# A change to a kernel

A Trainium2 kernel in raw Bass. Each change is traced through the code before it is run; then its result is given, and at the end why.

## The inputs

From the reference program:

~~~python
D_MODEL = 1024
BATCH = 1
SEQ = 256
DEPTH = 1
GDN_HEADS = 8
GDN_DK = 128
GDN_DV = 128
GDN_CONV = 4
CHUNK = 64
SC_WIDTH = D_MODEL
SC_CONV = 3
D_FF_RAW = (8 * D_MODEL + 2) // 3
D_FF = (D_FF_RAW + 255) // 256 * 256
EPS = 1e-6
N_MOD = 6
QK_W = GDN_HEADS * GDN_DK
V_W = GDN_HEADS * GDN_DV
QKV_W = 2 * QK_W + V_W
Q_OFF = 0
K_OFF = Q_OFF + QK_W
V_OFF = K_OFF + QK_W
Z_OFF = V_OFF + V_W
A_OFF = Z_OFF + V_W
BETA_OFF = A_OFF + GDN_HEADS
SCB_OFF = BETA_OFF + GDN_HEADS
SCC_OFF = SCB_OFF + SC_WIDTH
SCX_OFF = SCC_OFF + SC_WIDTH
GA_OFF = SCX_OFF + SC_WIDTH
GB_OFF = GA_OFF + D_MODEL
IN_COLS = GB_OFF + D_MODEL
N_HEADS = 16
HEAD_DIM = D_MODEL // N_HEADS
D_FF_2 = ((8 * D_MODEL // 3 + 255) // 256) * 256
CONV_WIDTH = 3
N_MIXERS = 2
MOBA_BLOCK = 256
MOBA_TOPK = 3
MOBA_QCHUNK = 32
SB_QBLOCK = 128
REL_BUCKETS = 32
REL_MAX_DIST = 128
NORM_EPS = 1e-6
NEG = -1e30
_drawn_inputs = setup_inputs
def setup_inputs(seed=0):
    out = dict(first_inputs(seed))
    for name, value in second_inputs(seed + 1).items():
        if name != "x":
            out[name + "_2"] = value
    return out
def setup_inputs(seed=0):
    import zlib
    import numpy as np
    out = dict(_drawn_inputs(seed))
    spreads = {}
    factors = {'norm1_w': 6.663,
     'gdn_a_log': 2.777,
     'gdn_norm_w': 8.0,
     'norm2_w': 8.0,
     'normf_w': 2.704,
     'attn_norm_2': 6.297,
     'ffn_norm_2': 4.148,
     'conv_b_2': 4.265,
     'final_norm_2': 2.905}
    for name, (base, spread) in spreads.items():
        noise = np.random.default_rng([zlib.crc32(name.encode()), seed]).standard_normal(out[name].shape)
        drawn = base * np.exp(spread * noise) if base else spread * noise
        out[name] = jnp.asarray(drawn.astype(out[name].dtype))
    for name, factor in factors.items():
        out[name] = (out[name] * factor).astype(out[name].dtype)
    return out
~~~

## The kernel

This version passes the check below. Parts that the changes do not touch are left out, as marked.

~~~python
from contextlib import ExitStack
import numpy as np
import concourse.bass as bass
from concourse import mybir
F32 = mybir.dt.float32
F32R = mybir.dt.float32r
ALU = mybir.AluOpType
ACT = mybir.ActivationFunctionType
T = 256
NEG = -1e30
BANKS = 8
RAW = 3
# ... lines 13 to 15 left out
STREAMS = 3
WARM = 9
LEVELS = [1, 2, 4, 8, 16, 32]
VEC = {}
_at = 0
for _name, _n in (("c", 8), ("b_ada", 48), ("b_ada_f", 16), ("norm1", 8), ("gdn_conv", 96), ("gdn_norm", 1),
                  ("sc_conv", 24), ("norm2", 8), ("normf", 8), ("attn_norm", 8), ("ffn_norm", 8),
                  ("conv2", 132), ("conv2_b", 44), ("final", 8), ("a_log", 1), ("dt", 1), ("rel", 16)):
    VEC[_name] = _at
    _at += _n
# ... lines 26 to 32 stand in the diff
EARLY = CST["cmask"]
def constants():
    c = np.zeros((128, NCST), np.float32)
# ... lines 36 to 45 stand in the diff
    return c
def distances():
    c = np.zeros((32, 768), np.float32)
    d = 255 - np.arange(384)
    n = np.maximum(d, 1).astype(np.float32)
    large = 16 + (np.log(n / np.float32(16)) / np.float32(np.log(8.0)) * np.float32(16)).astype(np.int32)
    bucket = np.where(d < 16, np.maximum(d, 0), np.minimum(large, 31))
    for e in range(384):
# ... lines 54 to 68 left out
    def up(self, *event):
        self.count += self.step
        self.at[event] = self.count
        return self.sem, self.step
    def wait_ge(self, eng, *event):
        if Signal.counting:
            return
        n = self.at[event]
        if self.known.get(id(eng), 0) < n:
            self.known[id(eng)] = n
            eng.wait_ge(self.sem, n)
class Counting:
    def then_inc(self, sem, step):
        return self
# ... lines 83 to 86 left out
    def matmul(self, out, weights, moving, start=True, stop=True, skip_group_check=True):
        return self
    def transpose(self, out, in_, eye):
        return self
    def activation(self, out, in_, fn, bias=None, scale=None, accum_out=None):
        return self
    def memset(self, out, value):
        return self
# ... lines 95 to 100 left out
    def tensor_tensor(self, out, in0, in1, op):
        return self
    def tensor_scalar(self, out, in0, s0, s1, op0, op1=None):
        return self
    def scalar_tensor_tensor(self, out, in0, scalar, in1, op0, op1):
        return self
# ... lines 107 to 120 left out
MM = dict(stop=True, skip_group_check=True)
# ... lines 122 to 124 left out
def _program(nc, a, out, ctx):
    def sb(name, shape, dt=F32, where=ctx):
        return where.enter_context(nc.sbuf_tensor(name, shape, dt))
# ... lines 128 to 135 left out
    p_mm, p_misc, p_gdn, p_att, p_norm = (signal("pe_" + n) for n in ("mm", "misc", "gdn", "att", "norm"))
    a_hi, a_ev, a_misc, a_gdn, a_att, a_norm = (signal("act_" + n) for n in ("hi", "ev", "misc", "gdn", "att", "norm"))
    v_lo, v_ev, v_misc, v_gdn, v_att, v_norm = (signal("dve_" + n) for n in ("lo", "ev", "misc", "gdn", "att", "norm"))
    g_gdn, g_norm = (signal("pool_" + n) for n in ("gdn", "norm"))
    psum = [ctx.enter_context(nc.psum_tensor(f"ps{i}", [128, 512], F32)) for i in range(BANKS)]
# ... lines 141 to 146 left out
    cst = sb("cst", [128, NCST])
# ... lines 148 to 155 left out
    mixer = ExitStack()
    QT = sb("QT", [128, 8, T], where=mixer)
    KT = sb("KT", [128, 8, T], where=mixer)
    GA = KT
    V = sb("V", [128, 8, 2, 128], where=mixer)
    ZS = sb("ZS", [128, 8, T], where=mixer)
    M = sb("M", [128, 8, T], where=mixer)
    YH = sb("YH", [128, 8, T], F32R, where=mixer)
    YL = sb("YL", [128, 8, T], F32R, where=mixer)
    G40 = sb("G40", [64, T], where=mixer)
    GH = sb("GH", [8, T], F32R, where=mixer)
    GL = sb("GL", [8, T], F32R, where=mixer)
    eyeR = sb("eyeR", [8, 8], F32R, where=mixer)
    onesR = sb("onesR", [128, 128], F32R, where=mixer)
    GC = sb("GC", [128, 2, 40], where=mixer)
    ngc = sb("ngc", [128, 2, 8], where=mixer)
    neg = sb("neg", [128, 2, 8], where=mixer)
    kdc = sb("kdc", [128, 8], where=mixer)
# ... lines 174 to 184 stand in the diff
    RB = sb("RB", [16, 384], where=phase)
    DC = sb("DC", [32, 768], where=phase)
    ffn = ExitStack()
    FH = sb("FH", [128, 22, T], F32R, where=ffn)
    FL = sb("FL", [128, 22, T], F32R, where=ffn)
    ffn.close()
    QA = sb("QA", [128, 8, T], where=phase)
# ... lines 192 to 195 left out
    heads = [dict(p=sb(f"ap{i}", [128, 384], where=phase), pt=sb(f"apt{i}", [128, 3, 128], where=phase),
                  st=sb(f"ast{i}", [128, 8], where=phase), bank=psum[4 + i]) for i in range(4)]
# ... lines 198 to 203 left out
        return vec[:, VEC[name] + i:VEC[name] + i + n]
    def flat(t, j):
        return t[:, 2 * j:2 * j + 2, :].rearrange("p a b -> p (a b)")
    def pair(buf):
        return buf[:, :].rearrange("p (a b) -> p a b", a=2)
    eye = cst[:, CST["eye"]:CST["eye"] + 128]
    ones = cst[:, CST["ones"]:CST["ones"] + 128]
# ... lines 211 to 217 stand in the diff
    items, units, products = [], [], []
    def item(src, n, **kw):
        items.append(dict(src=src, n=n, i=len(items), units=[], **kw))
        return items[-1]
    def ada_item(b, kp, rows=False):
        item(a["ada"][b, :, 2048 * kp:2048 * (kp + 1)], 2048, ada=(b, kp), rows=rows)
    def unit(it, p, c, n, kn, width, k0):
        u = len(units)
        units.append(dict(u=u, item=it, c=c, n=n, kn=kn, width=width, p=p, k0=k0, at=len(p["units"])))
        it["units"].append(u)
        p["units"].append(u)
    def product(kind, j, src, x, width=256, split=False, parts=((0, 2048),)):
# ... lines 230 to 232 left out
        k0 = 0
        for at, n in parts:
            it = item(src[:, at:at + n], n, ada=None, rows=False)
            p["items"].append(it["i"])
            for c in range(0, n, 1024):
                m = min(1024, n - c)
                unit(it, p, c, m, m // width, width, k0)
                k0 += m // width
# ... lines 241 to 356 left out
        slot, before = yield from take(acc)
        emit("turn", b, 0, slot, bank, before)
        misc.give(bank, a_misc, "row", b)
        bank, before = yield from take(misc)
# ... lines 361 to 368 left out
        bank, before = yield from take(misc)
# ... lines 370 to 381 left out
        s, before = yield from take(sq)
# ... lines 383 to 388 left out
        s, before = sq.take()
        bank, bfree = misc.take()
# ... lines 391 to 399 left out
        bank, before = misc.take()
# ... lines 401 to 408 left out
        m, before = tmp.take()
# ... lines 410 to 421 left out
        kind, j, bank = p["kind"], p["j"], p["banks"][0]
        m, before = (yield from take(tmp)) if kind == "v" else (None, None)
# ... lines 424 to 436 left out
        (s0, f0), (s1, f1) = sq.take(), sq.take()
        emit("silu", j, 0, m, s0, f0, s1, f1)
        yield
        bank, before = yield from take(misc)
# ... lines 441 to 462 left out
        bank, before = yield from take(misc)
# ... lines 464 to 516 left out
        m, before = yield from take(tmp)
# ... lines 518 to 579 left out
        elif kind in ("z", "gb", "ga"):
# ... lines 581 to 617 left out
        elif kind in ("q2", "k2", "v2"):
# ... lines 619 to 623 left out
        elif kind in ("ug", "uv"):
# ... lines 625 to 671 left out
    def operands_of(p, unit):
        src, k0, kn = p["x"][2], unit["k0"], unit["kn"]
# ... lines 674 to 740 left out
        elif src in ("yb", "m", "f", "f2"):
# ... lines 742 to 750 left out
        elif src in ("yb", "m", "f", "f2"):
# ... lines 752 to 791 left out
    def sync_engine(e):
        e.dma_start(vec[:, :], a["vec"]).then_inc(*d_vec.up("vec"))
        for it in items:
# ... lines 795 to 798 left out
            if i == named["fg", 4]["items"][0]:
                v_misc.wait_ge(e, "rb")
                e.dma_start(bass.AP(a["scratch"].tensor, 0, [[384, 16], [6144, 32], [1, 384]]),
                            RB[:, None, :].broadcast_to([16, 32, 384])).then_inc(*d_rb.up("rb"))
# ... lines 803 to 810 left out
            if i == 0:
                e.dma_start(cst[:, 0:EARLY], a["cst"][:, 0:EARLY]).then_inc(*d_cst.up("cst"))
            if i == 1:
                e.dma_start(X[:, :, :].rearrange("p a b -> p (a b)"), a["xt"]).then_inc(*d_x.up("x"))
            if i == named["ab", 0]["items"][0]:
                e.dma_start(cst[:, EARLY:NCST], a["cst"][:, EARLY:NCST]).then_inc(*d_masks.up("masks"))
# ... lines 817 to 824 left out
    def pe_product(e, u, t):
        un = units[u]
        p, k0, kn, width = un["p"], un["k0"], un["kn"], un["width"]
# ... lines 828 to 843 left out
        for k in range(kn):
# ... lines 845 to 847 left out
            else:
                ins = e.matmul(o, wh[:, k, 128 * t:128 * t + 128], x_lo[:, k0 + k, :], start=False, **MM)
        ins.then_inc(*p_mm.up(u, t))
    def pe_gdn(e, h, k, st):
        S, j = streams[st], h // 2
        bank, xz = S["bank"], S["xz"]
        if k == 0:
# ... lines 855 to 857 left out
            if before_head[h] is not None:
                a_gdn.wait_ge(e, "ln", before_head[h])
            e.matmul(bank[:, 0:T], one_hot, GH[:, :], start=True, **MM)
            e.matmul(bank[:, 0:T], one_hot, GL[:, :], start=False, **MM)
            v_misc.wait_ge(e, "l2", j, 1)
            e.transpose(bank[:, 256:384], KT[:, h, c0], eye).then_inc(*p_gdn.up(h, 0))
        elif k == 1:
            a_gdn.wait_ge(e, "eg", h)
            for c in range(2):
                e.matmul(bank[:, cs[c]], KT[:, h, cs[c]], KT[:, h, cs[c]], start=True, **MM)
            for c in range(2):
                ins = e.matmul(bank[:, 256 + 128 * c:384 + 128 * c], KT[:, h, cs[c]], QT[:, h, cs[c]], start=True, **MM)
            ins.then_inc(*p_gdn.up(h, 1))
# ... lines 871 to 877 stand in the diff
            if n == 1:
                a_gdn.wait_ge(e, "x", h)
            else:
# ... lines 881 to 927 stand in the diff
            e.matmul(bank[:, 0:T], onesR[:, :], S["sl"][:, :], start=False, **MM).then_inc(*p_gdn.up(h, k))
    def pe_attend(e, h, k, st):
        A, j, ht, rows = heads[st], h // 4, h // 2, slice(64 * (h % 2), 64 * (h % 2) + 64)
        bank = A["bank"]
        if k == 0:
            a_ev.wait_ge(e, "plain", named["q2", j]["p"])
            a_ev.wait_ge(e, "plain", named["k2", j]["p"])
            if before_attend[h] is not None:
                v_att.wait_ge(e, "lo", before_attend[h])
            v_misc.wait_ge(e, "rb")
            e.matmul(bank[:, 0:128], QA[rows, ht, 0:128], KA[rows, ht, 0:128], start=True, **MM)
            e.matmul(bank[:, 128:384], QA[rows, ht, 128:256], KA[rows, ht, 0:256], start=True, **MM).then_inc(
                *p_att.up("qk", h))
        elif k == 4:
            v_att.wait_ge(e, "p", h)
            for n in range(3):
                ins = e.transpose(bank[:, 128 * n:128 * n + 128], A["p"][:, 128 * n:128 * n + 128], eye)
            ins.then_inc(*p_att.up("turn", h))
        elif k == 5:
# ... lines 947 to 949 left out
            e.matmul(bank[rows, 0:256], VA[:, 0, vs], A["pt"][:, 0:2, :].rearrange("p a b -> p (a b)"), start=True, **MM)
            e.matmul(bank[rows, 128:256], VA[:, 1, vs], A["pt"][:, 2, :], start=False, **MM).then_inc(*p_att.up("av", h))
# ... lines 952 to 956 left out
    def tensor_engine(e):
        for ev in plan:
# ... lines 959 to 976 left out
            elif kind == "turn" and ev[2] == 1:
# ... lines 978 to 980 left out
                d_cst.wait_ge(e, "cst")
# ... lines 982 to 992 left out
            elif kind == "norm_sq":
                _, n, j, s, _, b, before = ev
                free(e, before)
                d_cst.wait_ge(e, "cst")
# ... lines 997 to 1001 left out
                e.matmul(psum[b][:, 0:T], ones, sqs[s][:, T:2 * T], start=False, **MM).then_inc(*p_norm.up("sq", n, j))
            elif kind == "norm_r" and ev[1] == N3:
                warm(e, N3, *ev[3:])
            elif kind == "close":
# ... lines 1006 to 1008 left out
                e.matmul(psum[b][:, 0:T], ones, sqs[s0][:, 0:T], start=True, **MM).then_inc(*p_norm.up("part", n))
# ... lines 1010 to 1012 left out
                e.matmul(psum[b][:, 0:T], ones, sqs[s][:, T:2 * T], start=False, **MM).then_inc(*p_norm.up("sum", n))
                warm(e, n, b2, before2)
            elif kind == "decays" and ev[1] == 3:
# ... lines 1016 to 1018 left out
                a_misc.wait_ge(e, "beta")
                for c in range(2):
                    e.transpose(psum[b][:, 64 * c:64 * c + 40], G40[0:40, cs[c]], eye[0:40, 0:40])
                e.matmul(psum[b][:, 128:136], G40[0:8, 127:128].to_broadcast([8, 128]), eye[0:8, 0:8], start=True,
                         **MM).then_inc(*p_misc.up("G"))
# ... lines 1024 to 1030 left out
            elif kind == "l2sum":
# ... lines 1032 to 1034 left out
                e.matmul(psum[b][:, :], ones, sqs[s][:, :], start=True, **MM).then_inc(*p_misc.up("l2sum", j, n))
            elif kind == "bias":
# ... lines 1037 to 1039 left out
                e.matmul(psum[b][0:16, 0:384], vec[0:32, VEC["rel"]:VEC["rel"] + 16], DC[:, 0:384], start=True,
                         **MM).then_inc(*p_misc.up("bias"))
# ... lines 1042 to 1047 left out
    def act_evacuate(e, p, m, before):
        kind, j, n = p["kind"], p["j"], p["p"]
        bank = psum[p["banks"][0]]
# ... lines 1051 to 1053 left out
        elif kind == "gb":
            v_misc.wait_ge(e, "GL")
            ins = e.activation(flat(M, j), bank[:, :], ACT.Copy)
        elif kind == "ga":
            p_gdn.wait_ge(e, 2 * j, 17)
            p_gdn.wait_ge(e, 2 * j + 1, 17)
            ins = e.activation(flat(GA, j), bank[:, :], ACT.Copy)
        elif kind == "scc":
            free(e, before)
            ins = e.activation(tmps[m][:, :], bank[:, :], ACT.Copy)
# ... lines 1064 to 1067 left out
        elif kind == "q2":
            ins = e.activation(flat(QA, j), bank[:, :], ACT.Copy, scale=0.125)
        elif kind == "k2":
            ins = e.activation(flat(KA, j), bank[:, :], ACT.Copy, scale=1.0)
        else:
            ins = e.activation(VA[:, :, 256 * j:256 * j + 256], pair(bank), ACT.Copy)
        ins.then_inc(*a_ev.up("plain", n))
    def act_gdn(e, h, k, st):
        S, b = streams[st], streams[st]["bank"]
        if k == 1:
            v_gdn.wait_ge(e, "k0", h)
# ... lines 1079 to 1097 stand in the diff
            e.activation(S["dec"][:, :, :], pair(b[:, 0:T]), ACT.Square).then_inc(*a_gdn.up("sq", h))
            a_gdn.wait_ge(e, "sq", h)
            e.activation(pair(S["sh"]), S["dec"][:, :, :], ACT.Copy).then_inc(*a_gdn.up("sh", h))
        elif k == 21:
            p_gdn.wait_ge(e, h, 20)
            g_gdn.wait_ge(e, "sl", h)
            ln_exp(e)
            e.activation(S["dec"][:, :, :], pair(b[:, 0:T]), ACT.Ln, scale=1.0 / 128, bias=eps).then_inc(
                *a_gdn.up("ln", h))
            a_gdn.wait_ge(e, "ln", h)
            e.activation(S["dec"][:, :, :], S["dec"][:, :, :], ACT.Exp, scale=-0.5).then_inc(*a_gdn.up("r", h))
    def act_attend(e, h, k, st):
        A, ht, rows = heads[st], h // 2, slice(64 * (h % 2), 64 * (h % 2) + 64)
        P, st8, b = A["p"], A["st"], A["bank"]
        if k == 2:
            v_att.wait_ge(e, "neg", h)
# ... lines 1114 to 1118 left out
        elif k == 4:
            p_att.wait_ge(e, "turn", h)
            e.activation(A["pt"][:, :, :].rearrange("p a b -> p (a b)"), b[:, 0:384], ACT.Copy).then_inc(
                *a_att.up("pt", h))
        elif k == 6:
            p_att.wait_ge(e, "av", h)
            e.activation(OH[rows, ht, :], b[rows, 0:256], ACT.Copy).then_inc(*a_att.up("hi", h))
    def act_parts(e, n, j, m):
        for i in range(2):
# ... lines 1128 to 1135 left out
            if shift is None:
                e.activation(dst, src, ACT.Copy).then_inc(*a_norm.up("hi", n, kt))
            elif i:
                e.activation(src, src, ACT.Identity, bias=shift).then_inc(*a_norm.up("shifted", n, kt))
                a_norm.wait_ge(e, "shifted", n, kt)
                e.activation(dst, src, ACT.Copy).then_inc(*a_norm.up("hi", n, kt))
            else:
                e.activation(dst, src, ACT.Identity, bias=shift).then_inc(*a_norm.up("hi", n, kt))
    def act_ln_exp(e, n, b):
        ln_exp(e)
        e.activation(R[:, :], psum[b][:, 0:T], ACT.Ln, scale=1.0 / 1024, bias=eps).then_inc(*a_norm.up("ln", n))
        a_norm.wait_ge(e, "ln", n)
        e.activation(R[:, :], R[:, :], ACT.Exp, scale=-0.5).then_inc(*a_norm.up("r", n))
    def scalar_engine(e):
        loaded[0] = None
        for ev in plan:
            kind = ev[0]
            if kind == "hi":
# ... lines 1154 to 1159 left out
                e.activation(whl[u % HALF][0][:, 0:n], raw[i % RAW][:, c:c + n], ACT.Copy).then_inc(*a_hi.up(u))
# ... lines 1161 to 1237 left out
            elif kind == "silu":
                _, j, _, m, s0, f0, s1, f1 = ev
# ... lines 1240 to 1263 left out
            elif kind == "decays":
                k = ev[1]
                if k == 0:
# ... lines 1267 to 1270 left out
                    e.activation(G40[32:40, :], psum[p["banks"][0]][32:40, 0:T], ACT.Sigmoid).then_inc(
                        *a_misc.up("beta"))
                elif k == 1:
# ... lines 1274 to 1281 left out
                    e.activation(dt_abs, dt_abs, ACT.Ln, bias=ones[0:8, 0:1]).then_inc(*a_misc.up("softplus"))
                elif k == 2:
                    v_misc.wait_ge(e, "G40")
                    e.activation(GH[:, :], G40[0:8, :], ACT.Copy).then_inc(*a_misc.up("GH"))
                    e.activation(eyeR[:, :], eye[0:8, 0:8], ACT.Copy).then_inc(*a_misc.up("eyeR"))
                    e.activation(onesR[:, :], ones, ACT.Copy).then_inc(*a_misc.up("onesR"))
                elif k == 4:
                    v_misc.wait_ge(e, "kdc")
                    e.activation(kdc[:, :], kdc[:, :], ACT.Exp).then_inc(*a_misc.up("kdc"))
                    e.activation(neg[:, :, :], GC[:, :, 0:8], ACT.Exp).then_inc(*a_misc.up("neg"))
# ... lines 1292 to 1309 left out
            elif kind == "oz" and ev[2] == 1:
                h = ev[1]
                v_gdn.wait_ge(e, "gated", h)
                finished(e, named["scout", 3])
                e.activation(YH[:, h, :], QT[:, h, :], ACT.Copy).then_inc(*a_gdn.up("oz", h))
            elif kind == "y_hi":
# ... lines 1316 to 1320 left out
                e.activation(flat(dst, j), tmps[m][:, :], ACT.Copy).then_inc(*a_ev.up("hi", src, j))
# ... lines 1322 to 1326 left out
    def dve_gdn(e, h, k, st):
        S, b, j = streams[st], streams[st]["bank"], h // 2
        xz, l2, dec = S["xz"], S["l2"], S["dec"]
        beta = [GC[:, c, 32 + h:33 + h] for c in range(2)]
        if k == 1:
            p_gdn.wait_ge(e, h, 0)
            v_misc.wait_ge(e, "neg")
            d_masks.wait_ge(e, "masks")
            if before_head[h] is not None:
                v_gdn.wait_ge(e, "normed", before_head[h])
            for c in range(2):
                e.scalar_tensor_tensor(out=dec[:, c, :], in0=b[:, cs[c]], scalar=ngc[:, c, h:h + 1], in1=cmask,
                                       op0=ALU.add, op1=ALU.add).then_inc(*v_gdn.up("dec", h, c))
            a_misc.wait_ge(e, "kdc")
            e.tensor_scalar(S["k0"][:, :], b[:, 256:384], kdc[:, h:h + 1], None, ALU.mult).then_inc(*v_gdn.up("k0", h))
        elif k == 2:
            p_gdn.wait_ge(e, h, 1)
            a_gdn.wait_ge(e, "dec", h)
# ... lines 1345 to 1384 stand in the diff
                                   in1=dec[:, :, :].rearrange("p a b -> p (a b)"), op0=ALU.mult,
                                   op1=ALU.mult).then_inc(*v_gdn.up("normed", h))
    def dve_attend(e, h, k, st):
        A, ht, rows = heads[st], h // 2, slice(64 * (h % 2), 64 * (h % 2) + 64)
        P, st8, b = A["p"], A["st"], A["bank"]
        if k == 1:
            p_att.wait_ge(e, "qk", h)
            d_u.wait_ge(e, "u")
            e.tensor_tensor_reduce(out=P[:, 0:128], in0=b[:, 0:128], in1=U[:, h, 128:256], scale=1.0, scalar=-3.0e38,
                                   op0=ALU.add, op1=ALU.max, accum_out=st8[:, 0:1]).then_inc(*v_att.up("s0", h))
            e.tensor_tensor_reduce(out=P[:, 128:384], in0=b[:, 128:384], in1=U[:, h, :], scale=1.0, scalar=-3.0e38,
                                   op0=ALU.add, op1=ALU.max, accum_out=st8[:, 1:2]).then_inc(*v_att.up("s1", h))
            v_att.wait_ge(e, "s1", h)
            e.tensor_scalar(st8[:, 2:4], st8[:, 0:2], -1.0, None, ALU.mult).then_inc(*v_att.up("neg", h))
# ... lines 1399 to 1404 left out
        elif k == 7:
            a_att.wait_ge(e, "hi", h)
            e.tensor_tensor(OL[rows, ht, :], b[rows, 0:256], OH[rows, ht, :].bitcast(F32), ALU.subtract).then_inc(
                *v_att.up("lo", h))
    def dve_conv(e, n):
        p = products[n]
        kind, j, m, b = p["kind"], p["j"], p["m"], psum[p["banks"][0]]
        up = kind in ("ug", "uv")
        off = {"q": 0, "k": 8, "v": 16, "ug": 0, "uv": 22}[kind]
        a_ev.wait_ge(e, "copy", n, 1)
        for s in (1, 2) if up else (1, 2, 3):
            for t in range(2):
# ... lines 1417 to 1424 left out
                e.scalar_tensor_tensor(out=cv, in0=b[:, T * t:T * t + T - s], scalar=tap, in1=cv, op0=ALU.mult,
                                       op1=ALU.add).then_inc(*v_ev.up("conv", n, s, t))
# ... lines 1427 to 1445 left out
    def dve_reduce(e, b, bank, previous):
# ... lines 1447 to 1451 left out
        e.tensor_reduce(adr[:, :], psum[bank][:, :].rearrange("p (a b) -> p a b", a=4), mybir.AxisListType.X,
                        ALU.add).then_inc(*v_misc.up("red", b))
# ... lines 1454 to 1456 left out
        e.tensor_tensor(col, adr[:, :], bias, ALU.add).then_inc(*v_misc.up("mod", b))
# ... lines 1458 to 1468 left out
    def dve_parts(e, n, j, m):
        kt = 2 * j
        a_norm.wait_ge(e, "hi", n, kt)
# ... lines 1472 to 1478 left out
        ins.then_inc(*v_norm.up("lo", n, kt))
    def dve_mod_scale(e, n, half):
# ... lines 1481 to 1486 left out
        e.scalar_tensor_tensor(out=w1c[:, at:at + m], in0=modc[:, 8 * blk + at:8 * blk + at + m], scalar=1.0,
                               in1=v(name, at, m), op0=ALU.add, op1=ALU.mult).then_inc(*v_norm.up("w1c", n, half))
    def residual_col(n, kt):
        return {N1: 16, N2: 40}[n] + kt
    def vector_engine(e):
        for ev in plan:
            kind = ev[0]
            if kind == "lo":
# ... lines 1495 to 1499 left out
                e.tensor_tensor(wl[:, 0:n], raw[i % RAW][:, c:c + n], wh[:, 0:n].bitcast(F32), ALU.subtract).then_inc(
# ... lines 1501 to 1507 left out
            elif kind == "ada":
                dve_ada(e, *ev[1:])
            elif kind == "scale":
                dve_scale(e, *ev[1:])
            elif kind == "parts":
                dve_parts(e, *ev[1:])
            elif kind == "mod_scale":
# ... lines 1515 to 1520 stand in the diff
                d_vec.wait_ge(e, "vec")
                ins = e.tensor_tensor(modc[:, 4 * blk:4 * blk + 4], psum[b][:, 0:4], v("b_ada", 4 * blk, 4), ALU.add)
                ins.then_inc(*v_misc.up(*(("mod", 0) if blk == 0 else ("turn", 1))))
                if blk == 0:
                    v_misc.at[("turn", 0)] = v_misc.at[("mod", 0)]
            elif kind == "red" and ev[2] == 1:
                dve_reduce(e, ev[1], ev[4], ev[5])
# ... lines 1528 to 1533 left out
            elif kind == "residual":
                _, n, j, pn = ev
                p = products[pn]
                b = psum[p["banks"][0]]
                finished(e, p)
                if n in (N1, N2):
                    mod_ready(e, *((4, 5) if n == N1 else (10, 11)))
                    for kt in (2 * j, 2 * j + 1):
                        x_written(e, n, kt)
                        c = residual_col(n, kt)
                        e.scalar_tensor_tensor(out=X[:, kt, :], in0=b[:, T * (kt % 2):T * (kt % 2) + T],
                                               scalar=modc[:, c:c + 1], in1=X[:, kt, :], op0=ALU.mult,
                                               op1=ALU.add).then_inc(*v_ev.up("x", n, kt))
                else:
                    x_written(e, n, 2 * j)
                    x_written(e, n, 2 * j + 1)
                    e.tensor_tensor(flat(X, j), flat(X, j), b[:, :], ALU.add).then_inc(*v_ev.up("x", n, 2 * j + 1))
                    v_ev.at[("x", n, 2 * j)] = v_ev.at[("x", n, 2 * j + 1)]
            elif kind == "close":
                n, p = ev[1], products[ev[2]]
                for i in range(2):
# ... lines 1555 to 1557 left out
                    if n in (N1, N2):
                        mod_ready(e, *((4, 5) if n == N1 else (10, 11)))
                        c = residual_col(n, kt)
                        e.scalar_tensor_tensor(out=X[:, kt, :], in0=b[:, 0:T], scalar=modc[:, c:c + 1], in1=X[:, kt, :],
                                               op0=ALU.mult, op1=ALU.add).then_inc(*v_ev.up("x", n, kt))
                    else:
                        e.tensor_tensor(X[:, kt, :], X[:, kt, :], b[:, 0:T], ALU.add).then_inc(*v_ev.up("x", n, kt))
# ... lines 1565 to 1571 left out
            elif kind == "l2":
# ... lines 1573 to 1575 left out
                e.tensor_tensor(dst, dst, sqs[s][:, :], ALU.mult).then_inc(*v_misc.up("l2", j, n))
            elif kind == "decays":
                k = ev[1]
                if k == 0:
                    p = products[ev[3]]
                    a_misc.wait_ge(e, "beta")
                    e.tensor_scalar(dt_y, psum[p["banks"][0]][0:8, 0:T], vec[0:8, VEC["dt"]:VEC["dt"] + 1], None,
                                    ALU.add).then_inc(*v_misc.up("dt_y"))
                elif k == 2:
                    a_misc.wait_ge(e, "softplus")
                    e.scalar_tensor_tensor(out=dt_g, in0=dt_y, scalar=0.0, in1=dt_abs, op0=ALU.max,
                                           op1=ALU.add).then_inc(*v_misc.up("softplus"))
# ... lines 1588 to 1590 left out
                    for c in range(2):
                        e.tensor_tensor_scan(G40[0:8, cs[c]], ones[0:8, :], dt_g[:, cs[c]], 0.0, ALU.mult,
                                             ALU.add).then_inc(*v_misc.up(*(("G40",) if c else ("G40", 0))))
                    a_misc.wait_ge(e, "GH")
                    e.tensor_tensor(GL[:, :], G40[0:8, :], GH[:, :].bitcast(F32), ALU.subtract).then_inc(
# ... lines 1596 to 1604 left out
                    e.tensor_scalar(neg[:, :, :], neg[:, :, :], -1.0, None, ALU.mult).then_inc(*v_misc.up("neg"))
# ... lines 1606 to 1615 left out
            elif kind == "scx":
# ... lines 1617 to 1619 left out
                e.tensor_tensor(tmps[m][:, :], tmps[m][:, :], psum[p["banks"][0]][:, :], ALU.mult).then_inc(
# ... lines 1621 to 1636 left out
            elif kind == "scb":
# ... lines 1638 to 1640 left out
                e.tensor_tensor(tmps[m][:, :], tmps[m][:, :], psum[p["banks"][0]][:, :], ALU.mult).then_inc(
                    *v_ev.up("scb", p["j"]))
                v_ev.at[("value", "yb", p["j"])] = v_ev.at[("scb", p["j"])]
            elif kind == "scout":
# ... lines 1645 to 1647 left out
                e.tensor_tensor(flat(M, j), flat(M, j), psum[p["banks"][0]][:, :], ALU.mult).then_inc(
                    *v_ev.up("scout", j))
            elif kind == "proj":
# ... lines 1651 to 1654 left out
                e.tensor_tensor(tmps[m][:, :], flat(GA, j), psum[p["banks"][0]][:, :], ALU.mult).then_inc(
# ... lines 1656 to 1658 left out
                e.tensor_tensor(tmps[m][:, :], tmps[m][:, :], flat(M, j), ALU.add).then_inc(*v_ev.up("value", "m", j))
            elif kind == "fu":
# ... lines 1661 to 1663 left out
                e.tensor_tensor(tmps[m][:, :], tmps[m][:, :], psum[p["banks"][0]][:, :], ALU.mult).then_inc(
# ... lines 1665 to 1672 left out
            elif kind == "y_lo":
                _, src, j, m = ev
                high, low = {"yb": (YH, YL), "m": (HH, HL), "f": (FH, FL), "f2": (FH2, FL2)}[src]
                a_ev.wait_ge(e, "hi", src, j)
                e.tensor_tensor(flat(low, j), tmps[m][:, :], flat(high, j).bitcast(F32), ALU.subtract).then_inc(
                    *v_ev.up("lo", src, j))
            elif kind == "bias":
                b = ev[3]
                p_misc.wait_ge(e, "bias")
                e.tensor_tensor(RB[:, :], psum[b][0:16, 0:384], DC[0:16, 384:768], ALU.add).then_inc(*v_misc.up("rb"))
# ... lines 1683 to 1686 left out
                        x_ready(e, N5, kt)
                        e.scalar_tensor_tensor(out=X[:, kt, :], in0=X[:, kt, :], scalar=v("final", kt), in1=R[:, :],
                                               op0=ALU.mult, op1=ALU.mult).then_inc(*v_norm.up("final", kt))
    def pool_engine(e):
        for ev in plan:
            kind = ev[0]
            if kind == "gdn_out":
# ... lines 1694 to 1709 stand in the diff
                    e.tensor_tensor(pair(S["sl"]), S["dec"][:, :, :], pair(S["sh"]).bitcast(F32),
                                    ALU.subtract).then_inc(*g_gdn.up("sl", h))
            elif kind == "parts":
                _, n, j, m = ev
                kt = 2 * j + 1
                a_norm.wait_ge(e, "hi", n, kt)
                e.tensor_tensor(HL[:, kt, :], tmps[m][:, T:2 * T], HH[:, kt, :].bitcast(F32), ALU.subtract).then_inc(
                    *g_norm.up("lo", n, kt))
            elif kind == "sq":
                _, n, j, s, _, s0 = ev
                a_norm.wait_ge(e, "sq", n, j)
                e.tensor_tensor(sqs[s][:, 0:T], sqs[s][:, 0:T], sqs[s][:, T:2 * T], ALU.add).then_inc(
                    *g_norm.up(*(("sum", n, j) if j else ("part", n, 0))))
                if j:
                    g_norm.wait_ge(e, "sum", n, j)
                    g_norm.wait_ge(e, "part", n, j - 1)
                    e.tensor_tensor(sqs[s][:, 0:T], sqs[s0][:, 0:T], sqs[s][:, 0:T], ALU.add).then_inc(
# ... lines 1727 to 1734 left out
    for engine in (sync_engine, tensor_engine, vector_engine, scalar_engine, pool_engine):
# ... lines 1736 to 1811 left out
~~~

## The check

Each version is built for the chip and then run in the instruction-level simulator with its race detector on. The run must end, and the outputs must be finite and agree with the reference within bounds. A version can fail by a data race, a semaphore race, a deadlock, NaN or inf, wrong values, a read of memory that it has not written, or a refusal by the build. The simulator fills memory that was never written with NaN and refuses most reads of bytes that still belong to an earlier tile. The race detector takes semaphore waits and drains, with what follows from them, as order. Queue order serves between TensorE's matmuls and transposes, except in the row-tile case below; on another engine it does not order a compute instruction's write after an earlier compute instruction's read, whatever the distance. It also counts as data races, when nothing orders them, two engines on one PSUM bank and 32-partition quadrant, reads included; two matmuls from different row tiles of one tiling mode into one bank and quadrant; and two Pool instructions in which different Q7 cores both read or both write the same 16 partitions, the cores being counted from each operand's start partition. A wait on an engine's compute instruction covers its earlier compute instructions. Most reads of SBUF or PSUM bytes last written under another tensor's name are refused, padding included.

## Change 1, to the kernel above

~~~diff
--- before.py
+++ after.py
@@ -26,7 +26,7 @@
 NVEC = _at
 CST = {}
 _at = 0
-for _name, _n in (("eye", 128), ("ones", 128), ("eps", 1), ("lnq", 1), ("cmask", 128), ("lev", 6 * 128)):
+for _name, _n in (("eye", 128), ("ones", 128), ("eps", 1), ("lnq", 1), ("cmask", 128), ("eye64", 64), ("lev", 6 * 64)):
     CST[_name] = _at
     _at += _n
 NCST = _at
@@ -36,10 +36,11 @@
     i = np.arange(128)
     c[:, CST["eye"]:CST["eye"] + 128] = np.eye(128)
     c[:, CST["cmask"]:CST["cmask"] + 128] = np.where(i[None, :] >= i[:, None], 0.0, NEG)
+    s, t = i[:, None] % 64, i[None, 0:64]
+    c[:, CST["eye64"]:CST["eye64"] + 64] = s == t
     for n, m in enumerate(LEVELS):
-        s, t = i[:, None], i[None, :]
         lev = (s // (2 * m) == t // (2 * m)) & (s // m % 2 == 0) & (t // m % 2 == 1)
-        c[:, CST["lev"] + 128 * n:CST["lev"] + 128 * (n + 1)] = np.where(lev, -1.0 if n == 0 else 1.0, 0.0)
+        c[:, CST["lev"] + 64 * n:CST["lev"] + 64 * (n + 1)] = np.where(lev, -1.0 if n == 0 else 1.0, 0.0)
     c[:, CST["ones"]:CST["ones"] + 128] = 1.0
     c[:, CST["eps"]] = 1e-6
     c[:, CST["lnq"]] = -0.5 * np.log(128.0)
@@ -174,11 +175,14 @@
     dt_y, dt_abs, dt_g = (M[0:8, n, :] for n in range(3))
     streams = [dict(
         dec=sb(f"dec{i}", [128, 2, 128], where=mixer), l2=sb(f"l2{i}", [128, 2, 128], where=mixer),
-        qk=sb(f"qk{i}", [128, 2, 128], where=mixer), d0=sb(f"d0{i}", [128, 2, 128], where=mixer),
-        d1=sb(f"d1{i}", [128, 2, 128], where=mixer), xz=sb(f"xz{i}", [128, 2, 2, 128], where=mixer),
-        y=sb(f"y{i}", [128, 2, 128], where=mixer), k0=sb(f"k0{i}", [128, 128], where=mixer),
-        qg=sb(f"qg{i}", [128, 128], where=mixer), sh=sb(f"sh{i}", [128, T], F32R, where=mixer),
-        sl=sb(f"sl{i}", [128, T], F32R, where=mixer), bank=psum[8 - STREAMS + i]) for i in range(STREAMS)]
+        qk=sb(f"qk{i}", [128, 2, 128], where=mixer), lc=sb(f"lc{i}", [128, 2, 64], where=mixer),
+        d0=sb(f"d0{i}", [128, 2, 64], where=mixer), d1=sb(f"d1{i}", [128, 2, 64], where=mixer),
+        xz=sb(f"xz{i}", [128, 2, 2, 64], where=mixer), y=sb(f"y{i}", [128, 2, 64], where=mixer),
+        inv=sb(f"inv{i}", [128, 2, 128], where=mixer), v=sb(f"v{i}", [128, 2, 128], where=mixer),
+        s1=sb(f"s1{i}", [128, 128], where=mixer),
+        k0=sb(f"k0{i}", [128, 128], where=mixer), qg=sb(f"qg{i}", [128, 128], where=mixer),
+        sh=sb(f"sh{i}", [128, T], F32R, where=mixer), sl=sb(f"sl{i}", [128, T], F32R, where=mixer),
+        bank=psum[8 - STREAMS + i]) for i in range(STREAMS)]
     mixer.close()
     phase = ExitStack()
     U = sb("U", [128, 16, T], where=phase)
@@ -211,7 +215,8 @@
     eps = cst[:, CST["eps"]:CST["eps"] + 1]
     lnq = cst[:, CST["lnq"]:CST["lnq"] + 1]
     cmask = cst[:, CST["cmask"]:CST["cmask"] + 128]
-    lev = cst[:, CST["lev"]:CST["lev"] + 768].rearrange("p (a b) -> p a b", a=6)
+    lev = cst[:, CST["lev"]:CST["lev"] + 384].rearrange("p (a b) -> p a b", a=6)
+    eye64 = cst[:, CST["eye64"]:CST["eye64"] + 64]
     lo, hi = slice(0, 64), slice(64, 128)
     c0, c1 = slice(0, 128), slice(128, 256)
     cs = (c0, c1)
@@ -871,7 +876,8 @@
         elif k == 2:
             v_gdn.wait_ge(e, "z", h)
             for c in range(2):
-                ins = e.transpose(bank[:, cs[c]], xz[:, 1, c, :], eye)
+                for g in (lo, hi):
+                    ins = e.matmul(bank[g, 64 * c:64 * c + 64], xz[g, 1, c, :], eye64[g, :], start=True, **MM)
             ins.then_inc(*p_gdn.up(h, 2))
         elif k < 13 and k % 2:
             n = (k - 1) // 2
@@ -881,47 +887,49 @@
                 v_gdn.wait_ge(e, "xz", h, n - 1)
             g_gdn.wait_ge(e, "d", h, n)
             for c in range(2):
-                ins = e.matmul(bank[:, cs[c]], S[f"d{n % 2}"][:, c, :], xz[:, 0, c, :], start=True, **MM)
+                for g in (lo, hi):
+                    ins = e.matmul(bank[g, 64 * c:64 * c + 64], S[f"d{n % 2}"][g, c, :], xz[g, 0, c, :], start=True,
+                                   **MM)
             ins.then_inc(*p_gdn.up(h, k))
         elif k < 13:
             n = (k - 2) // 2
             a_gdn.wait_ge(e, "y", h, n)
             for c in range(2):
-                if n < 5:
-                    e.matmul(bank[:, cs[c]], xz[:, 1, c, :], S["y"][:, c, :], start=True, **MM)
-                else:
-                    e.matmul(bank[lo, 64 * c:64 * c + 64], xz[lo, 1, c, lo], S["y"][lo, c, lo], start=True, **MM)
+                for g in (lo, hi) if n < 5 else (lo,):
+                    e.matmul(bank[g, 64 * c:64 * c + 64], xz[g, 1, c, :], S["y"][g, c, :], start=True, **MM)
             for c in range(2):
-                ins = e.matmul(bank[:, 256 + 128 * c:384 + 128 * c], S["y"][:, c, :], xz[:, 1, c, :], start=True, **MM)
+                for g in (lo, hi):
+                    ins = e.matmul(bank[g, 128 + 64 * c:192 + 64 * c], S["y"][g, c, :], xz[g, 1, c, :], start=True,
+                                   **MM)
             ins.then_inc(*p_gdn.up(h, k))
         elif k == 13:
-            v_gdn.wait_ge(e, "xz", h, 5)
+            v_gdn.wait_ge(e, "inv_hi", h)
             for c in range(2):
-                ins = e.matmul(bank[hi, 64 * c:64 * c + 64], S["l2"][lo, c, hi], xz[lo, 0, c, lo], start=True, **MM)
+                ins = e.matmul(bank[hi, 64 * c:64 * c + 64], S["l2"][lo, c, hi], xz[lo, 0, c, :], start=True, **MM)
             ins.then_inc(*p_gdn.up(h, k))
         elif k == 14:
             a_gdn.wait_ge(e, "y64", h)
             for c in range(2):
-                ins = e.matmul(bank[lo, 64 * c:64 * c + 64], S["y"][hi, c, lo], xz[hi, 1, c, hi], start=True, **MM)
+                ins = e.matmul(bank[lo, 64 * c:64 * c + 64], S["y"][hi, c, :], S["inv"][hi, c, hi], start=True, **MM)
             ins.then_inc(*p_gdn.up(h, k))
         elif k == 15:
-            v_gdn.wait_ge(e, "z64", h)
+            v_gdn.wait_ge(e, "inv", h)
             a_misc.wait_ge(e, "vturn", j)
-            e.matmul(bank[:, c0], xz[:, 1, 0, :], V[:, h, 0, :], start=True, **MM).then_inc(*p_gdn.up(h, k))
+            e.matmul(bank[:, c0], S["inv"][:, 0, :], V[:, h, 0, :], start=True, **MM).then_inc(*p_gdn.up(h, k))
         elif k == 16:
             v_gdn.wait_ge(e, "v0", h)
-            e.matmul(bank[:, c0], S["k0"][:, :], S["y"][:, 0, :], start=True, **MM).then_inc(*p_gdn.up(h, k))
+            e.matmul(bank[:, c0], S["k0"][:, :], S["v"][:, 0, :], start=True, **MM).then_inc(*p_gdn.up(h, k))
         elif k == 17:
             a_gdn.wait_ge(e, "s1", h)
-            e.matmul(bank[:, c0], KT[:, h, c1], S["d0"][:, 1, :], start=True, **MM).then_inc(*p_gdn.up(h, k))
+            e.matmul(bank[:, c0], KT[:, h, c1], S["s1"][:, :], start=True, **MM).then_inc(*p_gdn.up(h, k))
         elif k == 18:
             v_gdn.wait_ge(e, "r1", h)
-            e.matmul(bank[:, c0], xz[:, 1, 1, :], S["y"][:, 1, :], start=True, **MM).then_inc(*p_gdn.up(h, k))
+            e.matmul(bank[:, c0], S["inv"][:, 1, :], S["lc"][:, :, :].rearrange("p a b -> p (a b)"), start=True, **MM).then_inc(*p_gdn.up(h, k))
         elif k == 19:
             v_gdn.wait_ge(e, "v1", h)
-            e.matmul(bank[:, c0], S["y"][:, 0, :], S["qk"][:, 0, :], start=True, **MM)
-            e.matmul(bank[:, c1], S["d0"][:, 1, :], S["qg"][:, :], start=True, **MM)
-            e.matmul(bank[:, c1], S["d0"][:, 0, :], S["qk"][:, 1, :], start=False, **MM).then_inc(*p_gdn.up(h, k))
+            e.matmul(bank[:, c0], S["v"][:, 0, :], S["qk"][:, 0, :], start=True, **MM)
+            e.matmul(bank[:, c1], S["s1"][:, :], S["qg"][:, :], start=True, **MM)
+            e.matmul(bank[:, c1], S["v"][:, 1, :], S["qk"][:, 1, :], start=False, **MM).then_inc(*p_gdn.up(h, k))
         elif k == 20:
             g_gdn.wait_ge(e, "sl", h)
             e.matmul(bank[:, 0:T], onesR[:, :], S["sh"][:, :], start=True, **MM)
@@ -1079,19 +1087,24 @@
             ln_exp(e)
             e.activation(S["qg"][:, :], b[:, c1], ACT.Exp).then_inc(*a_gdn.up("eg", h))
             e.activation(S["dec"][:, :, :], S["dec"][:, :, :], ACT.Exp).then_inc(*a_gdn.up("dec", h))
+        elif k == 2:
+            v_gdn.wait_ge(e, "l2", h, 1)
+            for g in (lo, hi):
+                e.activation(S["lc"][g, :, :], S["l2"][g, :, g], ACT.Copy).then_inc(
+                    *a_gdn.up(*(("lc", h) if g is hi else ("lc_lo", h))))
         elif k == 3:
             p_gdn.wait_ge(e, h, 2)
-            e.activation(S["xz"][:, 0, :, :], pair(b[:, 0:T]), ACT.Copy).then_inc(*a_gdn.up("x", h))
+            e.activation(S["xz"][:, 0, :, :], pair(b[:, 0:128]), ACT.Copy).then_inc(*a_gdn.up("x", h))
         elif 4 <= k < 13 and k % 2 == 0:
             n = (k - 2) // 2
             p_gdn.wait_ge(e, h, k - 1)
-            e.activation(S["y"][:, :, :], pair(b[:, 0:T]), ACT.Copy).then_inc(*a_gdn.up("y", h, n))
+            e.activation(S["y"][:, :, :], pair(b[:, 0:128]), ACT.Copy).then_inc(*a_gdn.up("y", h, n))
         elif k == 14:
             p_gdn.wait_ge(e, h, 13)
-            e.activation(S["y"][hi, :, lo], pair(b[hi, 0:128]), ACT.Copy).then_inc(*a_gdn.up("y64", h))
+            e.activation(S["y"][hi, :, :], pair(b[hi, 0:128]), ACT.Copy).then_inc(*a_gdn.up("y64", h))
         elif k == 17:
             p_gdn.wait_ge(e, h, 16)
-            e.activation(S["d0"][:, 1, :], b[:, c0], ACT.Copy).then_inc(*a_gdn.up("s1", h))
+            e.activation(S["s1"][:, :], b[:, c0], ACT.Copy).then_inc(*a_gdn.up("s1", h))
         elif k == 20:
             p_gdn.wait_ge(e, h, 19)
             e.activation(QT[:, h, :], b[:, 0:T], ACT.Copy).then_inc(*a_gdn.up("o", h))
@@ -1345,40 +1358,41 @@
             for c in range(2):
                 e.scalar_tensor_tensor(out=l2[:, c, :], in0=b[:, cs[c]], scalar=beta[c], in1=dec[:, c, :],
                                        op0=ALU.mult, op1=ALU.mult).then_inc(*v_gdn.up("l2", h, c))
-            v_gdn.wait_ge(e, "l2", h, 1)
-            e.tensor_tensor(xz[:, 1, :, :], l2[:, :, :], lev[:, 0:1, :].broadcast_to([128, 2, 128]),
+            e.tensor_tensor(S["qk"][:, :, :], pair(b[:, 256:512]), dec[:, :, :], ALU.mult).then_inc(*v_gdn.up("qk", h))
+            a_gdn.wait_ge(e, "lc", h)
+            e.tensor_tensor(xz[:, 1, :, :], S["lc"][:, :, :], lev[:, 0:1, :].broadcast_to([128, 2, 64]),
                             ALU.mult).then_inc(*v_gdn.up("zl", h))
-            e.tensor_tensor(S["qk"][:, :, :], pair(b[:, 256:512]), dec[:, :, :], ALU.mult).then_inc(*v_gdn.up("qk", h))
-            v_gdn.wait_ge(e, "zl", h)
-            e.tensor_tensor(xz[:, 1, :, :], xz[:, 1, :, :], cst[:, None, 0:128].broadcast_to([128, 2, 128]),
-                            ALU.add).then_inc(*v_gdn.up("z", h))
             a_gdn.wait_ge(e, "eg", h)
             e.tensor_tensor(S["qg"][:, :], S["qg"][:, :], QT[:, h, c1], ALU.mult).then_inc(*v_gdn.up("qg", h))
+            v_gdn.wait_ge(e, "zl", h)
+            e.tensor_tensor(xz[:, 1, :, :], xz[:, 1, :, :], eye64[:, None, :].broadcast_to([128, 2, 64]),
+                            ALU.add).then_inc(*v_gdn.up("z", h))
         elif 5 <= k < 13 and k % 2:
             n = (k - 3) // 2
             p_gdn.wait_ge(e, h, k - 1)
             xz4 = xz[:, :, :, :].rearrange("p a b c -> p (a b c)")
-            e.tensor_tensor(xz4, xz4, b[:, :], ALU.subtract).then_inc(*v_gdn.up("xz", h, n))
+            e.tensor_tensor(xz4, xz4, b[:, 0:T], ALU.subtract).then_inc(*v_gdn.up("xz", h, n))
         elif k == 13:
             p_gdn.wait_ge(e, h, 12)
-            e.tensor_tensor(xz[lo, 0, :, lo], xz[lo, 0, :, lo], pair(b[lo, 0:128]), ALU.subtract).then_inc(
+            e.tensor_tensor(xz[lo, 0, :, :], xz[lo, 0, :, :], pair(b[lo, 0:128]), ALU.subtract).then_inc(
                 *v_gdn.up("x5", h))
-            e.tensor_tensor(xz[:, 1, :, :], xz[:, 1, :, :], pair(b[:, 256:512]), ALU.subtract).then_inc(
-                *v_gdn.up("xz", h, 5))
+            for g in (lo, hi):
+                e.tensor_tensor(S["inv"][g, :, g], xz[g, 1, :, :], pair(b[g, 128:256]), ALU.subtract).then_inc(
+                    *v_gdn.up("inv_hi" if g is hi else "inv_lo", h))
         elif k == 15:
             p_gdn.wait_ge(e, h, 14)
-            e.tensor_tensor(xz[lo, 1, :, hi], xz[lo, 1, :, hi], pair(b[lo, 0:128]), ALU.subtract).then_inc(
-                *v_gdn.up("z64", h))
+            e.tensor_scalar(S["inv"][lo, :, hi], pair(b[lo, 0:128]), -1.0, None, ALU.mult).then_inc(
+                *v_gdn.up("inv", h))
         elif k == 16:
             p_gdn.wait_ge(e, h, 15)
-            e.tensor_scalar(S["y"][:, 0, :], b[:, c0], beta[0], None, ALU.mult).then_inc(*v_gdn.up("v0", h))
+            e.tensor_scalar(S["v"][:, 0, :], b[:, c0], beta[0], None, ALU.mult).then_inc(*v_gdn.up("v0", h))
         elif k == 18:
             p_gdn.wait_ge(e, h, 17)
-            e.scalar_tensor_tensor(out=S["y"][:, 1, :], in0=b[:, c0], scalar=neg[:, 1, h:h + 1], in1=V[:, h, 1, :],
+            e.scalar_tensor_tensor(out=S["lc"][:, :, :].rearrange("p a b -> p (a b)"), in0=b[:, c0], scalar=neg[:, 1, h:h + 1], in1=V[:, h, 1, :],
                                    op0=ALU.mult, op1=ALU.add).then_inc(*v_gdn.up("r1", h))
         elif k == 19:
             p_gdn.wait_ge(e, h, 18)
-            e.tensor_scalar(S["d0"][:, 0, :], b[:, c0], beta[1], None, ALU.mult).then_inc(*v_gdn.up("v1", h))
+            e.tensor_scalar(S["v"][:, 1, :], b[:, c0], beta[1], None, ALU.mult).then_inc(*v_gdn.up("v1", h))
         elif k == 21:
             a_gdn.wait_ge(e, "r", h)
             e.scalar_tensor_tensor(out=QT[:, h, :], in0=QT[:, h, :], scalar=v("gdn_norm"),
@@ -1515,6 +1529,8 @@
                 dve_mod_scale(e, *ev[1:])
             elif kind == "begin":
                 e.memset(G40[:, :], 0.0).then_inc(*v_misc.up("zero"))
+                for S in streams:
+                    e.memset(S["inv"][hi, :, lo], 0.0).then_inc(*v_misc.up("zero_inv"))
             elif kind == "turn" and ev[2] == 1:
                 _, blk, _, s, b, _ = ev
                 p_misc.wait_ge(e, "turn", blk)
@@ -1694,16 +1710,16 @@
                 _, h, k, st = ev
                 S = streams[st]
                 if k == 2:
-                    v_gdn.wait_ge(e, "l2", h, 1)
+                    a_gdn.wait_ge(e, "lc", h)
                     for n in (1, 2):
-                        e.tensor_tensor(S[f"d{n % 2}"][:, :, :], S["l2"][:, :, :],
-                                        lev[:, n:n + 1, :].broadcast_to([128, 2, 128]), ALU.mult).then_inc(
+                        e.tensor_tensor(S[f"d{n % 2}"][:, :, :], S["lc"][:, :, :],
+                                        lev[:, n:n + 1, :].broadcast_to([128, 2, 64]), ALU.mult).then_inc(
                             *g_gdn.up("d", h, n))
                 elif k in (4, 6, 8):
                     n = (k - 2) // 2
                     p_gdn.wait_ge(e, h, k - 1)
-                    e.tensor_tensor(S[f"d{n % 2}"][:, :, :], S["l2"][:, :, :],
-                                    lev[:, n + 2:n + 3, :].broadcast_to([128, 2, 128]), ALU.mult).then_inc(
+                    e.tensor_tensor(S[f"d{n % 2}"][:, :, :], S["lc"][:, :, :],
+                                    lev[:, n + 2:n + 3, :].broadcast_to([128, 2, 64]), ALU.mult).then_inc(
                         *g_gdn.up("d", h, n + 2))
                 elif k == 20:
                     a_gdn.wait_ge(e, "sh", h)
~~~

### Trace

1. The hunks, in order.
- Constants: `eye64` (64 columns) added after `cmask`; `lev` shrinks to 6×64, built from `s = i % 64`.
- Streams: new `lc`, `inv`, `v`, `s1`; `d0`, `d1`, `y` become [128,2,64], `xz` [128,2,2,64].
- Views `lev` (384 columns) and `eye64`.
- `pe_gdn` k=2: transposes become four 64×64 matmuls over `g in (lo, hi)` into the stream bank.
- `pe_gdn` k=3..19: levels split by `g`; k=13 waits `inv_hi`, k=15 `inv`; later operands are `inv`, `v`, `s1`, `lc`.
- `act_gdn`: new k=2 writes `lc` from `l2`, events `lc_lo`, `lc`; evacuations narrow to `b[:, 0:128]`; `s1` written.
- `dve_gdn`: k=2 reordered and waits `lc`; k=13, k=15 write `inv`; k=16, 18, 19 write `v`, `lc`.
- `begin`: memset of `inv[hi, :, lo]` per stream.
- Pool: `d0`/`d1` from `lc`, waits `lc`.

2. Constants. Widths: 128+128+1+1+128+64+384 = 834. `EARLY` = 258, so `eye64` arrives with the `masks` DMA. DVE waits `d_masks.wait_ge(e, "masks")` at k=1; PE k=2 waits DVE's `z`, which comes later, so `eye64[g, :]` is loaded. Stream space per partition, in elements: old 256×6+512+128×2+512−256 reduces to dec 256, l2 256, qk 256, d0 256, d1 256, xz 512, y 256, k0 128, qg 128, sh 256, sl 256 = 2816; new 256×3+128×3+256+128+256+256+128+128+128+512 = 2944. Growth is 512 bytes per stream. The total cannot be formed.

3. Do the split matmuls collide in the bank? PE k=2 issues, with no wait between them:
- c=0, lo: rows 0-63, output partitions 0-63, columns 0:64.
- c=0, hi: rows 64-127, output partitions 64-127, columns 0:64.
- c=1, lo and hi: the same, columns 64:128.
The Trainium skill, "PSUM — Partial Sum Buffer", states that two TensorE writes from different row tiles of one tiling mode collide on one bank and quadrant. The lo row tile writes quadrants 0-1 and the hi row tile quadrants 2-3, so inside k=2 to k=12 no quadrant is shared. Every matmul has `start=True` and is its own group; clearing bits leaves the data of neighbouring columns.

4. The crossing steps. k=12, lo tile to quadrants 0-1, hi tile to 2-3. k=13 writes `bank[hi, ...]` from the lo row tile, quadrants that k=12's hi tile wrote. Order: DVE k=13 waits `p_gdn (h, 12)`, PE k=13 waits `inv_hi`. k=14 writes `bank[lo, ...]` from the hi row tile after `y64`, which ACT raises after `(h, 13)`. Both crossings sit behind semaphore chains. k=15 follows `inv`, which follows `(h, 14)`.

5. Two engines on the bank at k=2. DVE reads `b` for `l2` and then `qk`; ACT's new copy reads only SBUF `l2`. PE k=2 overwrites columns 0:128 after `z`, issued after `qk` on DVE, and a wait covers earlier instructions. At k=13 DVE reads `b[lo, 0:128]` and `b[g, 128:256]`; `inv_hi` is the last of the three, and PE k=13 waits on it.

6. New event order and deadlock. DVE k=2: `l2` twice, `qk`, wait `lc`. ACT k=2 waits `l2 (h, 1)`, raised before DVE blocks. ACT's earlier k=1 work waits `k0`, raised at DVE k=1. With streams interleaved in plan order, ACT's step for (h, 2) needs only DVE's step (h, 2), and the reverse wait needs ACT to have passed plan entries that precede it, which depend on earlier entries only. The lines that dispatch `act_gdn` per k are left out. Pool waits `lc` at k=2 without anything in k=2 waiting on Pool.

7. Reuse of `lc`. Writers: ACT k=2, DVE k=18. Readers: DVE k=2, Pool k=2,4,6,8, PE k=18.
- Pool's last read is `d (h, 5)` at k=8; PE k=11 waits it; DVE k=18 waits `(h, 17)`. Ordered.
- ACT's write at k=2 before DVE's write at k=18: DVE waited `lc` at k=2.
- Next head on the stream: ACT k=2 waits `l2` of the new head; DVE reached it after its own k=19 wait on `(h, 18)`. The PE read is complete.
- ACT's read of `l2` against the next head's write: DVE waited `lc` in the earlier head; PE k=13's read of `l2[lo, c, hi]` is covered by `(h, 14)`.

8. `inv`: who writes each quarter before PE k=15 reads all of `inv[:, 0, :]`?
- [lo,lo], [hi,hi]: k=13. [lo,hi]: k=15. [hi,lo]: memset at `begin` on DVE.
- The memset increments `v_misc`, PE waits `v_gdn "inv"`; both are DVE, and a wait on an engine's compute instruction covers its earlier compute instructions.
- `zero_inv` is raised three times; the count moves consistently and `zero` keeps its value.
- Aliasing: `inv` lives in `mixer` beside `G40`, zeroed at the same point; `phase` and `ffn` tensors take those bytes after the mixer by name. No instruction rewrites [hi,lo], so it stays zero for heads 0 to 7.
- Next head's k=13 write against PE k=18's read: DVE waited `(h, 18)` at k=19.

9. Same-engine hazards on DVE. k=2: `zl` writes `xz[:,1]`, `z` waits `zl`. `qg` waits `eg`. k=5 updates `xz4` after `(h, 4)`, which follows `z` through PE k=2 and `x` through PE k=3. k=13 reads `xz[g,1]`, written at `xz (h, 4)`; PE k=11 waited on it, and DVE waits `(h, 12)`. k=16 writes `v[:,0]` after the previous head's k=19 read, covered through `normed`. `s1` and `qk` are covered by the same chain. SBUF inputs start on the same partition in each two-input instruction; PSUM supplies one input at most.

10. Pool cores. `d`, `lc`, `lev` all start at partition 0 over 128 partitions, so each core keeps its own 16. `d1` written at k=2 (n=1), rewritten at k=4 (n=1) after `(h, 3)`; `d0` at k=6 after `(h, 5)`. Ordered behind the PE reads.

11. Values.
- `lc[g, c, :]` holds the diagonal 64-blocks of `l2`; levels 1..32 have blocks of at most 64, so all old level masks lay on those diagonals and `s % 64` reproduces them.
- k=2: `xz[g,1,c].T @ eye64[g]` is Z transposed; `pair(b[:, 0:128])` gives c-major 64 columns.
- k=4..10: X updates at columns 0:128, Z updates at 128:256; `xz4` flattens (a, c, 64) to 256 columns, matching `b[:, 0:T]`.
- k=12, n=5: X update only lo, Z at 128:256; k=13 reads exactly these.
- k=14: `y[hi, c, :]` with `inv[hi, c, hi]` equals the old operands. The old [lo,hi] block was 0 before the subtraction, so −1 × bank is the same.
- k=18: `r1` into flattened `lc`, 128 columns, read the same way; k=19 uses `v[:,0]`, `s1`, `v[:,1]` in the old roles.
- At k=5 `b[hi, 0:128]` and all of 128:256 were written at k=4.

12. Weighing. No printed access is left unordered, every read has a prior writer under its name, and the algebra maps one to one. The riskiest new access is the lo/hi row-tile matmuls into one bank, closed by disjoint quadrants and, at the crossings, by `v_gdn.wait_ge(e, "inv_hi", h)` and `a_gdn.wait_ge(e, "y64", h)`. Remaining risks are the unseen dispatch of ACT k=2 and 1.5 KiB more SBUF. The version is expected to pass.

Verdict before the run: it passes the check (chance of passing: 77 in 100).

### Result

The version passed the check. It also gave the right result on a Trainium2 chip.

## Why change 1 passed

A near version failed with a data race:

~~~text
PsumBankConflict: PSUM bank conflict (core 0): PE WRITE(ps5) and the earlier DVE READ(ps5) both use PSUM bank 5, partitions 64-95, and nothing orders them: the earlier instruction is DVE instruction #161 and engine PE is only synchronized with DVE instructions through #159.
Prior Instruction I-8728 : DVE TensorTensor out=[dt.float32@inv0_set+16448:[[256, 64], [128, 2], [1, 64]]] in=[dt.float32@xz0_set+16512:[[256, 64], [1, 128]], dt.float32@ps5_set+32896:[[512, 64], [1, 128]]] op=AluOpType.subtract  update:S[s_dve_gdn]++1
[cut]
~~~

From that version to this one:

~~~diff
--- before.py
+++ after.py
@@ -904,5 +904,5 @@
             ins.then_inc(*p_gdn.up(h, k))
         elif k == 13:
-            v_gdn.wait_ge(e, "x5", h)
+            v_gdn.wait_ge(e, "inv_hi", h)
             for c in range(2):
                 ins = e.matmul(bank[hi, 64 * c:64 * c + 64], S["l2"][lo, c, hi], xz[lo, 0, c, :], start=True, **MM)
@@ -910,5 +910,4 @@
         elif k == 14:
             a_gdn.wait_ge(e, "y64", h)
-            v_gdn.wait_ge(e, "inv_hi", h)
             for c in range(2):
                 ins = e.matmul(bank[lo, 64 * c:64 * c + 64], S["y"][hi, c, :], S["inv"][hi, c, hi], start=True, **MM)
~~~

The easiest place to break was PE step `k == 13`, which writes `bank[hi, 64 * c:64 * c + 64]` while DVE step `k == 13` has a new read of the same partitions, `pair(b[g, 128:256])` for `g` = `hi`. The columns are disjoint (0:128 against 128:256), but the check counts two engines on one bank and 32-partition quadrant as a race, and the Trainium skill, "PSUM — Partial Sum Buffer", states the same: a different address in one bank and quadrant still collides.

`v_gdn.wait_ge(e, "inv_hi", h)` closes it. `inv_hi` is the last of DVE's three bank reads, and the wait covers the earlier two.

The near version waited on `x5`, the first of the three, and took `inv_hi` only at `k == 14`. The message fits: PE is synchronized through DVE #159, likely `x5`; #161, two instructions later, is the subtract into `inv0` reading `ps5`. Its offset 16448 = 64×256+64 is `inv[hi, :, hi]`, and 32896 = 64×512+128 is `b[hi, 128:256]`. The PE write is likely the `k == 13` matmul, the message being cut.

The kernel before the change was protected by `v_gdn.wait_ge(e, "xz", h, 5)`, also DVE's last bank read of that step. The chip run gave the right result; the near version on a chip is not run.

The trace in hindsight. Step 5 decided it: it found that `inv_hi` is the last of DVE's three bank reads at k=13 and that PE k=13 waits on it. Steps 3 and 4 closed the row-tile risk, and step 12 named the same wait, though chiefly for row tiles rather than the DVE read. No step on ordering or values is found false. The totals recount: 834 columns, 2816 against 2944 elements, 512 bytes per stream. Two figures are wrong: the expression in step 2, `256×6+512+128×2+512−256`, gives 2560, and only without its last term the 2816 of the list; and the 1.5 KiB of step 12 counts the streams alone, while `cst` shrinks from 1154 to 834 columns, 1280 bytes, so that the tensors together grow by 256 bytes per partition. Step 6 rested on the left-out dispatch of `act_gdn` and plan order, step 8 on the unseen position of `begin`, step 2 on an unformed space total. The pass and the correct chip result settle those doubts: ACT k=2 is issued, nothing deadlocks, and the space fits.

To carry over. When a change splits a DVE evacuation of a PSUM bank into several instructions, check that the next matmul into that bank is ordered, by a wait or a drain or what follows from them, after the last one that touches its quadrants, even where the columns differ and the matmul's data comes from an earlier one.
